# A change to a kernel

A Trainium2 kernel in raw Bass. Each change is traced through the code before it is run; then its result is given, and at the end why.

## The inputs

From the reference program:

~~~python
D_MODEL = 1024
BATCH = 1
SEQ = 512
DEPTH = 1
DEC_BATCH = 8
DEC_SEQ = 1
PAST_LEN = 4096
PAGE_SIZE = 128
GDN_HEADS = 4
GDN_DK = 128
GDN_DV = 128
CONV_W = 4
CHUNK = 64
MLA_HEADS = 4
Q_LORA = 384
KV_LORA = 256
QK_NOPE = 128
QK_ROPE = 64
V_HEAD = 128
ROPE_THETA = 10000.0
Q_BLOCK = 128
MEM_TOKENS = 256
MEM_HEADS = 4
MEM_HD = 128
D_FF = -(-8 * D_MODEL // (3 * 256)) * 256
EPS = 1e-6
GDN_QK = GDN_HEADS * GDN_DK
GDN_V = GDN_HEADS * GDN_DV
CONV_DIM = 2 * GDN_QK + GDN_V
MLA_QDIM = MLA_HEADS * (QK_NOPE + QK_ROPE)
MLA_KVDIM = MLA_HEADS * (QK_NOPE + V_HEAD)
MLA_SCALE = (QK_NOPE + QK_ROPE) ** -0.5
MEM_DIM = MEM_HEADS * MEM_HD
MIX_OUT = GDN_V + MLA_HEADS * V_HEAD
IN_SPLITS = (CONV_DIM, CONV_DIM + GDN_V, CONV_DIM + GDN_V + GDN_HEADS,
             CONV_DIM + GDN_V + 2 * GDN_HEADS, CONV_DIM + GDN_V + 2 * GDN_HEADS + Q_LORA)
IN_DIM = IN_SPLITS[-1] + KV_LORA + QK_ROPE
kernel_name = 'hybrid_gdn_mla_mem_decoder_step'
F32 = jnp.float32
~~~

The reference program's inputs, by name, type and shape:

~~~text
x_prompt: float32 [1, 512, 1024]
x_sample: float32 [8, 1, 1024]
cache_mla_ckv: float32 [1, 320, 128, 256]
cache_mla_kpe: float32 [1, 320, 128, 64]
cache_mem_k: float32 [1, 8, 256, 4, 128]
cache_mem_v: float32 [1, 8, 256, 4, 128]
state_gdn_S: float32 [1, 8, 4, 128, 128]
state_gdn_conv: float32 [1, 8, 3, 1536]
page_table: int32 [8, 32]
mem_prompt: float32 [1, 256, 1024]
norm_mix_g: float32 [1, 1024]
w_in: float32 [1, 1024, 2760]
gdn_conv_w: float32 [1, 4, 1536]
gdn_A_log: float32 [1, 4]
gdn_dt_bias: float32 [1, 4]
gdn_out_norm_g: float32 [1, 128]
mla_q_a_norm_g: float32 [1, 384]
mla_w_q_b: float32 [1, 384, 768]
mla_kv_a_norm_g: float32 [1, 256]
mla_w_kv_b: float32 [1, 256, 1024]
mla_qn_nope_g: float32 [1, 128]
mla_qn_rope_g: float32 [1, 64]
mla_kn_nope_g: float32 [1, 128]
mla_kn_rope_g: float32 [1, 64]
w_mix_out: float32 [1, 1024, 1024]
norm_mem_g: float32 [1, 1024]
mem_wq: float32 [1, 1024, 512]
mem_wk: float32 [1, 1024, 512]
mem_wv: float32 [1, 1024, 512]
mem_wo: float32 [1, 512, 1024]
mem_qn_g: float32 [1, 128]
mem_kn_g: float32 [1, 128]
norm_ffn_g: float32 [1, 1024]
ffn_w_gate: float32 [1, 1024, 2816]
ffn_w_up: float32 [1, 1024, 2816]
ffn_w_down: float32 [1, 2816, 1024]
~~~

## The kernel

This version passes the check below. Parts that the changes do not touch are left out, as marked.

~~~python
import concourse.bass as bass
from concourse import mybir
from contextlib import ExitStack
import numpy as np
F32 = mybir.dt.float32
F32R = mybir.dt.float32r
I32 = mybir.dt.int32
ALU = mybir.AluOpType
ACT = mybir.ActivationFunctionType
AX = mybir.AxisListType.X
RMAX = bass.bass_isa.ReduceOp.max
P = 128
# ... lines 13 to 16 left out
NB = 8
# ... lines 18 to 20 left out
H = 4
# ... lines 22 to 24 left out
CONV = 3 * H * HD
NCC = CONV // P
TAPS = 4
QL = 384
KL = 256
RO = 64
HALF = RO // 2
PAGES = 32
# ... lines 33 to 39 left out
MLA_SCALE = (HD + RO) ** -0.5
MEM_SCALE = HD ** -0.5
LEVELS = 6
TAIL = 2 * H + QL + KL + RO
# ... lines 44 to 78 left out
    def __init__(self, eng, sem, at=0):
        self.eng, self.sem, self.n = eng, sem, at
# ... lines 81 to 91 left out
def build_in(nc, io, ctx):
    names = {}
    def sem(name):
        if name not in names:
            names[name] = nc.alloc_semaphore(name=name)
        return names[name]
# ... lines 98 to 101 left out
    def sb(name, shape, dt=F32):
        return ctx.enter_context(nc.sbuf_tensor(name, shape, dt))
    bank = [ctx.enter_context(nc.psum_tensor(f"bank{i}", [P, 512], F32)) for i in range(8)]
# ... lines 105 to 118 left out
    table = sb("table", [1, NB * PAGES], I32)
# ... lines 120 to 122 left out
    arena = sb("arena", [P, ARENA])
# ... lines 124 to 127 left out
    def at(off, *dims, p=P):
        n = 1
        for d in dims:
            n *= d
        assert off + n <= ARENA, (off, dims)
        v = arena[0:p, off:off + n]
        if len(dims) == 2:
            v = v.rearrange("p (a b) -> p a b", a=dims[0])
        if len(dims) == 3:
            v = v.rearrange("p (a b c) -> p a b c", a=dims[0], b=dims[1])
        return v
    def bc(ap, *shape):
        return ap.broadcast_to(list(shape))
# ... lines 141 to 165 left out
    A_QNT = 16448
    A_QPT = 18528
    A_KNT = 33068
    A_V = 35116
    keep = sb("keep", [P, 724])
    qabs = keep[:, 0:64].rearrange("p (b k h) -> p b k h", b=NB, k=2)
    qps = keep[0:RO, 64:96].rearrange("p (b h) -> p b h", b=NB)
# ... lines 173 to 196 left out
    def norm_transpose(tag, xs, gain, dst, ready, extra_sync=None):
# ... lines 198 to 203 left out
        with nc.Block() as block:
# ... lines 205 to 209 left out
            def _(act):
                st = Steps(act, sem(f"nt_act_{tag}"))
                for i, (x, rows, loaded) in enumerate(xs):
# ... lines 213 to 215 left out
                    st(nc.scalar.activation(ssq[0:rows, i:i + 1], ssq[0:rows, i:i + 1], ACT.Ln, scale=1.0 / DM, bias=eps[0:rows, :]))
# ... lines 217 to 251 left out
    eps = sb("eps", [P, 1])
# ... lines 253 to 259 left out
    small_in = sem("small_in")
    eps_set = sem("eps_set")
    with nc.Block() as block:
        @block.vector
        def _(dve):
            nc.vector.memset(eps[:], EPS).then_inc(eps_set, 1)
            nc.vector.memset(keep[:], 0.0).then_inc(eps_set, 1)
            nc.vector.memset(at(A_QKV, NCC, TAPS - 1 + T)[:, :, 0:TAPS - 1], 0.0).then_inc(eps_set, 1)
    def stage1_loads(sp):
# ... lines 269 to 274 left out
        sp.dma_start(at(A_TAILW, KD, TAIL), w_in[:, :, CONV + H * HD:CONV + H * HD + TAIL]).then_inc(tail_in, 16)
# ... lines 276 to 279 left out
        for dst, name, n in ((g_mem, "norm_mem_g", KD), (g_ffn, "norm_ffn_g", KD), (g_qa, "mla_q_a_norm_g", 3),
                             (g_qn, "mla_qn_nope_g", 1), (g_kn, "mla_kn_nope_g", 1), (g_mq, "mem_qn_g", 1),
                             (g_out, "gdn_out_norm_g", 1)):
            sp.dma_start(dst, gain_col(name, n), allow_slow_non_contiguous=True).then_inc(small_in, 16)
        for dst, name in ((r_kv, "mla_kv_a_norm_g"), (r_qr, "mla_qn_rope_g"), (r_kr, "mla_kn_rope_g"),
                          (r_mk, "mem_kn_g"), (r_qn, "mla_qn_nope_g"), (r_kn, "mla_kn_nope_g"), (r_mq, "mem_qn_g")):
            sp.dma_start(dst, gain_row(name)).then_inc(small_in, 16)
        sp.dma_start(alog, gain_row("gdn_A_log")).then_inc(small_in, 16)
        sp.dma_start(dtb, gain_row("gdn_dt_bias")).then_inc(small_in, 16)
        sp.dma_start(table[:], io["page_table"].rearrange("b n -> (b n)").partition_broadcast(1)).then_inc(small_in, 16)
    SMALL_IN = 16 * 17
# ... lines 291 to 299 left out
    kv = at(A_KV, NTA, KL + RO)
# ... lines 301 to 311 left out
    with nc.Block() as block:
        @block.sync
        def _(sp):
            with sp.Fori(1, 4) as i:
                for s in range(4):
                    sp.wait_ge(pj_done, i * 4 + (s - 3))
                    sp.dma_start(ring[s], w_in[:, :, bass.ds(i * 512 + s * P, P)]).then_inc(ring_in[s], 16)
        @block.tensor
        def _(pe):
            pe.wait_ge(tail_in, 48)
            for n, (t, a) in enumerate(TAILS):
                rows = P if t < NT else NB
                lo, wd = ((0, 2 * H + QL), (2 * H + QL, KL + RO))[a]
# ... lines 325 to 332 left out
            with pe.Fori(0, 4) as i:
# ... lines 334 to 344 left out
        def _(act):
# ... lines 346 to 357 left out
            with act.Fori(0, 3) as i:
                for s in range(4):
                    evacuate(i, s, qkv[:, bass.ds(i * 4 + s, 1), 3:3 + T].rearrange("p a t -> p (a t)"),
                             qkvs[:, bass.ds(i * 4 + s, 1), :].rearrange("p a t -> p (a t)"))
# ... lines 362 to 367 left out
        def _(dve):
# ... lines 369 to 375 left out
            for n, (t, a) in enumerate(TAILS):
                rows = P if t < NT else NB
                dve.wait_ge(tp_done, n + 1)
                if a:
                    nc.vector.tensor_copy(kv[0:rows, t, :], bank[n % 4][0:rows, 0:KL + RO]).then_inc(tp_free, 1)
# ... lines 381 to 391 left out
            with dve.Fori(1, 4) as i:
                for s in range(4):
                    split_low(i, s)
    q = at(A_Q, NTA * H, HD + RO)
# ... lines 396 to 398 left out
    qnT = at(A_QNT, H, TA)
    qpT = at(A_QPT, H, TA, p=RO)
    knT = at(A_KNT, H, T)
    vP = at(A_V, NT, H * HD)
    kpT = at(A_QA, T, p=RO)
# ... lines 404 to 413 left out
    WIDTH = [QL, KL, RO, HD, RO, HD]
    with nc.Block() as block:
        @block.scalar
        def _(act):
            st = Steps(act, sem("s3_act"))
            for g in range(2):
                for n in range(3 * g, 3 * g + 3):
                    m, w = NORMS[n], WIDTH[n]
                    act.wait_ge(s3_ss, n + 1)
                    st(nc.scalar.activation(sums3[n], sums3[n], ACT.Ln, scale=1.0 / w, bias=eps[:]))
# ... lines 424 to 426 left out
        def _(dve):
# ... lines 428 to 438 left out
            def rope(v, m, cos, sin):
                x1, x2 = v[:, :, :, 0:HALF], v[:, :, :, HALF:RO]
# ... lines 441 to 450 left out
            dve.wait_ge(small_in, SMALL_IN)
            squares(0, qa)
            squares(1, kv[:, :, 0:KL])
            squares(2, kv[:, :, KL:KL + RO])
            divide(0, qa).then_inc(s3_qa, 1)
            st(divide(1, kv[:, :, 0:KL]))
            st(nc.vector.tensor_tensor(kv[:, :, 0:KL], kv[:, :, 0:KL], row(r_kv, P, NTA, KL), ALU.mult))
            st(divide(2, kv[:, :, KL:KL + RO]))
            st(nc.vector.tensor_tensor(kv[:, :, KL:KL + RO], kv[:, :, KL:KL + RO], row(r_kr, P, NTA, RO), ALU.mult))
            rope(kv[:, :, KL:KL + RO].unsqueeze(2), 1, angles(C_COS, 1), angles(C_SIN, 1)).then_inc(s3_c, 1)
# ... lines 461 to 484 left out
            st(nc.vector.tensor_copy(kpT, bank[5][0:RO, :]))
            k4 = kk.rearrange("p t (h w) -> p (t h) w", h=H)
            qr = q[:, :, HD:HD + RO]
# ... lines 488 to 492 left out
            st(nc.vector.tensor_tensor(qr, qr, row(r_qr, P, NTA * H, RO), ALU.mult))
# ... lines 494 to 504 left out
            st(nc.vector.tensor_tensor(b8, qs[:, :, HD:HD + RO], row(kv[0:NB, NT, KL:KL + RO], NB, H, RO), ALU.mult))
# ... lines 506 to 512 left out
            st(nc.vector.tensor_copy(cnew[0:NB, :], kv[0:NB, NT, 0:KL]))
            dve.wait_ge(s3_t, 8)
            nc.vector.tensor_scalar(qnT[:, :, T:TA], b3(7, H, NB), g_qn, None, ALU.mult)
            nc.vector.tensor_copy(qpT[:, :, T:TA], b3(7, H, NB, p=RO, at=64)).then_inc(s3_e, 1)
            for h in range(H):
# ... lines 518 to 520 left out
                nc.vector.tensor_copy(qpT[:, h, 0:T], bank[4][0:RO, :]).then_inc(s3_e, 1)
# ... lines 522 to 534 left out
        def _(pe):
# ... lines 536 to 547 left out
            for t in range(NT):
                last = turn(bank[5][0:RO, t * P:(t + 1) * P], kv[:, t, KL:KL + RO], P)
# ... lines 550 to 571 left out
            for h in range(H):
                turn(bank[7][:, h * NB:(h + 1) * NB], q[0:NB, NT * H + h, 0:HD], NB)
                last = turn(bank[7][0:RO, 64 + h * NB:64 + (h + 1) * NB], q[0:NB, NT * H + h, HD:HD + RO], NB)
            last.then_inc(s3_t, 1)
            for h in range(H):
# ... lines 577 to 583 left out
                for t in range(NT):
                    last = turn(bank[4][0:RO, t * P:(t + 1) * P], q[:, t * H + h, HD:HD + RO], P)
# ... lines 586 to 605 left out
        def _(sp):
            sp.wait_ge(s3_c, 1)
            for o, (lo, w) in (("ckv", (0, KL)), ("kpe", (KL, RO))):
# ... lines 609 to 611 left out
    def attention(tag, qT_of, kT_of, v_of, keys_of, scale, dst_of, rope_of=None, causal=False, base=0, beside=None):
# ... lines 613 to 617 left out
        a_s, a_mx, a_exp, a_pn, a_pt, a_pte, a_o, a_oe = (sem(f"{tag}_{x}") for x in (
            "scored", "bias", "exp", "normed", "turned", "turned_taken", "out", "out_taken"))
        with nc.Block() as block:
# ... lines 621 to 658 left out
                        last.then_inc(a_o, 1)
            @block.scalar
            def _(act):
                exp_only(act)
                for n in range(n_items + 1):
                    if n < n_items:
                        nk = keys_of(items[n][1]) * P
                        act.wait_ge(a_mx, n + 1)
                        if n >= 2:
                            act.wait_ge(a_pt, n - 1)
                        nc.scalar.activation(prob[:, n % 2, 0:nk], bank[n % 2][:, 0:nk], ACT.Exp, bias=nbias[:, n % 2:n % 2 + 1],
                                             scale=scale, accum_out=total[:, n % 2:n % 2 + 1]).then_inc(a_exp, 1)
                    m = n - 1
                    if m >= 0:
                        nk = keys_of(items[m][1]) * P
                        act.wait_ge(a_pt, m + 1)
                        if m >= 2:
                            act.wait_ge(a_o, m - 1)
                        nc.scalar.activation(probT[:, m % 2, 0:nk], bank[2 + m % 2][:, 0:nk], ACT.Copy).then_inc(a_pte, 1)
            @block.vector
            def _(dve):
                st = Steps(dve, sem(f"{tag}_dve"))
                for n in range(n_items + 2):
                    if n < n_items:
                        t = items[n][1]
                        nk = keys_of(t) * P
                        dve.wait_ge(a_s, n + 1)
                        if causal:
                            diag = bank[n % 2][:, nk - P:nk]
                            st(nc.vector.tensor_tensor(diag, diag, con[:, C_CAUS:C_CAUS + P], ALU.add))
                        if n >= 2:
                            dve.wait_ge(a_exp, n - 1)
                        st(nc.vector.tensor_reduce(nbias[:, n % 2:n % 2 + 1], bank[n % 2][:, 0:nk], AX, ALU.max))
                        nc.vector.tensor_scalar(nbias[:, n % 2:n % 2 + 1], nbias[:, n % 2:n % 2 + 1], -scale, None, ALU.mult).then_inc(a_mx, 1)
                    m = n - 1
                    if 0 <= m < n_items:
                        nk = keys_of(items[m][1]) * P
                        dve.wait_ge(a_exp, m + 1)
                        st(nc.vector.reciprocal(total[:, m % 2:m % 2 + 1], total[:, m % 2:m % 2 + 1]))
                        nc.vector.tensor_scalar(prob[:, m % 2, 0:nk], prob[:, m % 2, 0:nk], total[:, m % 2:m % 2 + 1], None, ALU.mult).then_inc(a_pn, 1)
                    m = n - 2
                    if 0 <= m < n_items:
                        h, t = items[m]
                        dve.wait_ge(a_o, m + 1)
                        nc.vector.tensor_copy(dst_of(h, t), bank[4 + m % 2][:, 0:P]).then_inc(a_oe, 1)
                    if beside:
                        beside.step(dve, n, n_items)
    A_CV, A_S4 = 0, 10500
    cv = at(A_CV, NCC, T)
    cw48, cw = at(A_S4 + 40, P, p=TAPS * NCC), at(A_S4 + 168, TAPS, NCC)
    conv_in, conv_turned, conv_done = sem("conv_weights_in"), sem("conv_weights_turned"), sem("conv_chunk")
    conv_chain = sem("conv_dve")
    CONV_STEPS = [(c + d, t) for c in range(0, NCC, 2) for t in range(TAPS) for d in range(2)]
    class Convolution:
        @staticmethod
        def loads(sp):
            sp.dma_start(cw48, io["gdn_conv_w"].rearrange("o w (c p) -> (o w c) p", p=P)).then_inc(conv_in, 16)
        @staticmethod
        def turn(pe):
            pe.wait_ge(conv_in, 16)
            nc.tensor.transpose(bank[7][:, 0:TAPS * NCC], cw48, ident[0:TAPS * NCC, 0:TAPS * NCC]).then_inc(conv_turned, 1)
        @staticmethod
        def step(dve, n, of):
            if n == 0:
                dve.wait_ge(conv_turned, 1)
                nc.vector.tensor_copy(cw, b3(7, TAPS, NCC)).then_inc(conv_chain, 1)
            each = -(-len(CONV_STEPS) // of)
            for m, (c, t) in enumerate(CONV_STEPS):
                if not n * each <= m < (n + 1) * each:
                    continue
                dve.wait_ge(conv_chain, max(m, 1))
                w = cw[:, t, c:c + 1]
                if t == 0:
                    ins = nc.vector.tensor_scalar(cv[:, c, :], qkv[:, c, t:t + T], w, None, ALU.mult)
                else:
                    ins = nc.vector.scalar_tensor_tensor(cv[:, c, :], qkv[:, c, t:t + T], w, cv[:, c, :], ALU.mult, ALU.add)
                ins.then_inc(conv_chain, 1)
            if n == of - 1:
                dve.wait_ge(conv_chain, len(CONV_STEPS) + 1)
                dve.sem_inc(conv_done, 1)
# ... lines 739 to 744 stand in the diff
    dT = at(A_DT, NCH * H, CH, p=CH)
    dA = at(A_DA, NCH * H, CH, p=CH)
    GN = (NCH + 1) * H
    def gs(n, m=GN, p=CH):
        return at(A_GS + n * GN, m, p=p)
    beta, gate, bexp, edec, etail = (gs(n) for n in range(5))
    elast = gs(5, NCH * H, p=P)
    tmp1, tmp2 = gs(6), at(A_S4, GN, p=CH)
    cprev = at(A_S4 + 216, CONV, p=(TAPS - 1) * NB)
    ctap = at(A_S4 + 1752, NCC, NB * TAPS)
    ctap4 = ctap.rearrange("p c (b t) -> p c b t", t=TAPS)
    gtri = at(A_S4 + 2200, NCH * H, CH, p=CH)
# ... lines 757 to 763 stand in the diff
        "product", "taken", "squared", "norms", "conv", "silu", "gates", "gate_functions"))
    with nc.Block() as block:
        @block.sync
        def _(sp):
            sp.dma_start(cprev, io["state_gdn_conv"].rearrange("o b w c -> (o b w) c")).then_inc(f_in, 16)
            sp.dma_start(io["s_conv"][0, :, 0:TAPS - 2, :], io["state_gdn_conv"][0, :, 1:TAPS - 1, :]).then_inc(f_out, 16)
# ... lines 770 to 775 stand in the diff
            pe.wait_ge(f_in, 16)
            for c in range(NCC):
                last = nc.tensor.transpose(bank[1][:, c * 24:(c + 1) * 24], cprev[:, c * P:(c + 1) * P], ident[0:24, 0:24])
            last.then_inc(f_pe, 1)
            for c in range(NCC):
                nc.tensor.transpose(bank[2 + c // 4][0:3, (c % 4) * P:(c % 4 + 1) * P], qkv[:, c, T:T + 3], ident)
                last = nc.tensor.transpose(bank[5 + c // 4][0:NB, (c % 4) * P:(c % 4 + 1) * P], qkvs[:, c, :], ident)
            last.then_inc(f_pe, 1)
            pe.wait_ge(f_g, 2)
            pe.wait_ge(f_ev, 7)
            nc.tensor.matmul(bank[0][0:CH, 0:32], tri, gate[:, 0:32], start=True, stop=True)
            nc.tensor.matmul(bank[0][:, 64:96], ones[0:CH, :], gate[:, 0:32], start=True, stop=True).then_inc(f_pe, 1)
            pe.wait_ge(f_g, 3)
            for n in range(4):
                last = nc.tensor.matmul(bank[1 + n][0:CH, :], ones[0:CH, 0:CH], gtri[:, 8 * n:8 * n + 8, :].rearrange("p a b -> p (a b)"), start=True, stop=True)
            last.then_inc(f_pe, 1)
            for c in range(2 * H):
                pe.wait_ge(f_ss, c + 1)
                if c == 0:
                    pe.wait_ge(f_g, 4)
                if c == 7:
                    pe.wait_ge(sem("feat_ln"), 1)
                nc.tensor.matmul(bank[c % 7][:], ones, sqr[:, c % 2, :], start=True, stop=True).then_inc(f_pe, 1)
            pe.wait_ge(f_ss, 2 * H + 1)
            nc.tensor.matmul(bank[7][:, 0:64], ones, ssml[:, 0:64], start=True, stop=True).then_inc(f_pe, 1)
        @block.scalar
        def _(act):
            st = Steps(act, sem("feat_act"))
            b_, a_ = ba[0:CH, :, 0:H], ba[0:CH, :, H:2 * H]
            t1 = tmp1.rearrange("p (c h) -> p c h", h=H)
            nc.scalar.activation(beta.rearrange("p (c h) -> p c h", h=H), b_, ACT.Exp, scale=-1.0).then_inc(f_ga, 1)
            nc.scalar.activation(alog, alog, ACT.Exp).then_inc(f_ga, 1)
            act.wait_ge(f_g, 1)
            st(nc.scalar.activation(tmp1, tmp1, ACT.Exp))
            nc.scalar.activation(tmp1, tmp1, ACT.Ln, bias=1.0).then_inc(f_ga, 1)
            nc.scalar.activation(zS[:], zraw, ACT.Silu).then_inc(f_sil, 1)
            act.wait_ge(conv_done, 1)
            for c in range(NCC):
                nc.scalar.activation(cv[:, c, :], cv[:, c, :], ACT.Silu).then_inc(f_sil, 1)
            act.wait_ge(f_cv, 1)
            nc.scalar.activation(convs, convs, ACT.Silu).then_inc(f_sil, 1)
            exp_only(act)
            act.wait_ge(f_pe, 3)
            st(nc.scalar.activation(edec[:, 0:32], bank[0][0:CH, 0:32], ACT.Exp))
            nc.scalar.activation(elast, bank[0][:, 64:96], ACT.Exp).then_inc(f_ga, 1)
            act.wait_ge(f_g, 4)
            nc.scalar.activation(etail[:, 0:32], etail[:, 0:32], ACT.Exp)
            nc.scalar.activation(gbs[:, 1, :], gate[0:NB, 32:36], ACT.Exp)
            nc.scalar.activation(dT, dT, ACT.Exp)
            nc.scalar.activation(dA, dA, ACT.Exp).then_inc(f_ga, 1)
# ... lines 826 to 836 stand in the diff
            st = Steps(dve, sem("feat_dve"))
            t1, t2 = (v.rearrange("p (c h) -> p c h", h=H) for v in (tmp1, tmp2))
            st(nc.vector.tensor_tensor(t1, ba[0:CH, :, H:2 * H], row(dtb[0:CH, :], CH, NCH + 1, H), ALU.add))
            st(nc.vector.tensor_scalar(tmp2, tmp1, 0.0, None, ALU.max))
            nc.vector.scalar_tensor_tensor(tmp1, tmp2, -2.0, tmp1, ALU.mult, ALU.add).then_inc(f_g, 1)
            dve.wait_ge(f_ga, 1)
            st(nc.vector.tensor_scalar(beta, beta, 1.0, None, ALU.add))
            st(nc.vector.reciprocal(beta, beta))
            dve.wait_ge(f_ga, 3)
            st(nc.vector.tensor_tensor(tmp1, tmp1, tmp2, ALU.add))
            st(nc.vector.tensor_tensor(t1, t1, row(alog[0:CH, :], CH, NCH + 1, H), ALU.mult))
            nc.vector.tensor_scalar(gate, tmp1, -1.0, None, ALU.mult).then_inc(f_g, 1)
            st(nc.vector.tensor_copy(gbs[:, 0, :], beta[0:NB, 32:36]))
            dve.wait_ge(f_pe, 1)
            for t in range(TAPS - 1):
                last = nc.vector.tensor_copy(ctap4[:, :, :, t], bank[1][:, 0:288].rearrange("p (c b t) -> p c b t", c=NCC, t=3)[:, :, :, t])
            last.then_inc(f_ev, 1)
            st(nc.vector.tensor_copy(ctap4[:, :, :, TAPS - 1], qkvs))
            dve.wait_ge(f_ev, 1)
            st(nc.vector.tensor_tensor(ctap4, ctap4, bc(cw.rearrange("p t c -> p c t").unsqueeze(2), P, NCC, NB, TAPS), ALU.mult))
            nc.vector.tensor_reduce(convs, ctap4, AX, ALU.add).then_inc(f_cv, 1)
            dve.wait_ge(f_pe, 2)
            for n in range(3):
                nc.vector.tensor_copy(cvo[:, n * 512:(n + 1) * 512], bank[2 + n][0:3, :]).then_inc(f_ev, 1)
                nc.vector.tensor_copy(cso[:, n * 512:(n + 1) * 512], bank[5 + n][0:NB, :]).then_inc(f_ev, 1)
            dve.wait_ge(f_g, 2)
            nc.vector.tensor_tensor(gtri, col(gate[:, 0:32], CH, 32, CH), row(tri, CH, 32, CH), ALU.mult).then_inc(f_g, 1)
            dve.wait_ge(f_ga, 4)
            nc.vector.tensor_tensor(bexp[:, 0:32], beta[:, 0:32], edec[:, 0:32], ALU.mult)
            st(nc.vector.tensor_copy(tmp2[:, 0:32], bank[0][0:CH, 0:32]))
            st(nc.vector.tensor_tensor(etail[:, 0:32], bank[0][0:CH, 64:96], tmp2[:, 0:32], ALU.subtract))
            dve.wait_ge(f_pe, 4)
            for n in range(4):
                st(nc.vector.tensor_tensor(dT[:, 8 * n:8 * n + 8, :], b3(1 + n, 8, CH, p=CH), col(tmp2[:, 8 * n:8 * n + 8], CH, 8, CH), ALU.subtract))
            st(nc.vector.tensor_scalar(dA, dT, -1.0, 0.0, ALU.mult, ALU.min))
            nc.vector.tensor_scalar(dT, dT, 0.0, None, ALU.min).then_inc(f_g, 1)
            dve.wait_ge(f_ga, 5)
            st(nc.vector.tensor_tensor(dT, dT, row(tri, CH, 32, CH), ALU.mult))
            st(nc.vector.tensor_tensor(dA, dA, row(con[0:CH, C_STR:C_STR + CH], CH, 32, CH), ALU.mult))
            st(nc.vector.tensor_tensor(dA, dA, col(beta[:, 0:32], CH, 32, CH), ALU.mult))
            dve.wait_ge(f_sil, 1)
            st(nc.vector.tensor_scalar(zS[:], zS[:], g_out, None, ALU.mult))
            for c in range(2 * H):
                dve.wait_ge(f_sil, c + 2)
                if c >= 2:
                    dve.wait_ge(f_pe, 4 + c - 1)
                nc.vector.tensor_tensor(sqr[:, c % 2, :], cv[:, c, :], cv[:, c, :], ALU.mult).then_inc(f_ss, 1)
            dve.wait_ge(f_sil, NCC + 2)
            s3 = ssml[:, 0:64].rearrange("p (c b) -> p c b", b=NB)
            r3 = ssml[:, 64:128].rearrange("p (c b) -> p c b", b=NB)
            nc.vector.tensor_tensor(s3, convs[:, 0:8, :], convs[:, 0:8, :], ALU.mult).then_inc(f_ss, 1)
            for c in range(2 * H):
                dve.wait_ge(f_rs, c + 1)
                nc.vector.scalar_tensor_tensor(cv[:, c, :], lnt[:, c, :], HD ** -0.5 if c < H else 1.0, cv[:, c, :], ALU.mult, ALU.mult)
            dve.wait_ge(f_rs, 2 * H + 1)
# ... lines 892 to 900 stand in the diff
    nope = [at(A_L + 1280 + n * 128, PAGES, H) for n in range(2)]
    quads = at(A_L + 1536, KL)
    prob = at(A_L + 1792, PAGES + 1, H)
    score = at(A_L + 1924, PAGES + 1, H)
    ssq = [at(A_L + 2056 + n * 128, PAGES, H) for n in range(2)]
    pmax = at(A_L + 2312, 12)
    qpcur = [at(A_L + 2324 + n * 8, 2 * H) for n in range(2)]
    A_R = A_L + 2340
    turned = [rounded(f"turned{n}", A_R + n * 512, 512) for n in range(2)]
    WQ = 2 * HD + 2 * H
    wka = rounded("wka", A_R + 1024, 4 * WQ)
    wkb = rounded("wkb", A_R + 1024 + 4 * WQ, 4 * 2 * HD)
    qsplit = rounded("qsplit", A_R + 1024 + 4 * WQ + 1024, 2 * 64)
    A_WV = A_R + 2048 + 4 * WQ + 128
    wvv = at(A_WV, 2, H * HD)
    wka4 = wka[:].rearrange("p (s k w) -> p s k w", s=2, k=2)
    wkb4 = wkb[:].rearrange("p (s k w) -> p s k w", s=2, k=2)
    qsplit5 = qsplit[:].rearrange("p (s b k h) -> p s b k h", s=2, b=NB, k=2)
    A_D = A_WV + 1024
    cb = at(A_D, NCC, CH)
    ktok = at(A_D + 768, 2, H * HD, p=CH)
    vb = at(A_D + 1792, H * HD, p=CH)
    osq = vb
    amat = at(A_D + 2304, H, CH, p=CH)
    mlev = amat
    attn = at(A_D + 2560, H, CH, p=CH)
    alev = at(A_D + 2816, LEVELS, H * CH, p=CH)
    o1 = at(A_D + 2816, H * HD, p=CH)
    vnew = at(A_D + 3328, H * HD, p=CH)
    xx = at(A_D + 4352, 2 * H, CH, p=CH)
    wneg = at(A_D + 4864, H, CH)
    state = at(A_D + 5120, H * HD)
# ... lines 933 to 943 stand in the diff
        "rstd", "maximum", "maximum_all", "bias", "exp", "values", "quadrants", "latent_sum", "latent"))
    g_cb, g_kt, g_k, g_vt, g_vb, g_aq, g_am, g_as, g_l0, g_m, g_d, g_w, g_we, g_vn, g_vne, g_qs, g_o1, g_av, g_rs, g_ss, g_on, g_kv, g_st, g_ot, g_y = (
        sem(f"gdn_{x}") for x in ("chunk", "k_turned", "k_scaled", "v_turned", "v_scaled", "products", "masked", "levels", "first",
                                  "level_m", "level_d", "w", "w_taken", "v_new", "v_new_taken", "q_state", "q_state_scaled",
                                  "attn_v", "out_rstd", "out_squares", "out_normed", "k_v", "state", "out_turned", "out"))
    g_x = [sem(f"gdn_inverse_{n}") for n in range(LEVELS)]
    g_me = [sem(f"gdn_level_m_taken_{n}") for n in range(LEVELS - 1)]
    PAGE_CREDIT = 2
    def page_done(g):
        return g + (1 + PAGE_CREDIT)
    def page_free(g):
        return g + (PAGE_CREDIT - 1)
    SLOT_SOFT, SLOT_MAX, SLOT_EXP, SLOT_PV = 0, 1, 3, 6
    PV_PER = 4
    PV_SLOTS = -(-(PAGES + 1) // PV_PER)
    SLOT_QD = SLOT_PV + PV_SLOTS
    S_K, S_V, S_A, S_L0 = 0, 1, 2, 4
    S_LVL = [(6 + 2 * n, 7 + 2 * n) for n in range(LEVELS - 1)]
    S_W, S_U, S_Q, S_O, S_S, S_OT = 17, 19, 20, 22, 23, 26
    p_w = sem("weights_split")
    with nc.Block() as block:
        @block.sync
        def _(sp):
            sp.wait_ge(p_w, 1)
            sp.dma_start(qpair[0:RO, :, 0, :], qps).then_inc(sem("pair_in"), 16)
            sp.dma_start(qpair[RO:P, :, 1, :], qps).then_inc(sem("pair_in"), 16)
            sp.wait_ge(sem("pair_in"), 32)
        @block.vector
        def _(dve):
            st = Steps(dve, sem("prelude_dve"))
            nc.vector.memset(qpair, 0.0).then_inc(p_w, 1)
            for k in range(2):
                raw = w3[:, k, :, :]
                for n, (dst, lo, hd) in enumerate(((wka4, H, 0), (wkb4, 0, 2))):
                    hi_v = dst[:, 0, k, lo:lo + 2 * HD].rearrange("p (h w) -> p h w", h=2)
                    lo_v = dst[:, 1, k, lo:lo + 2 * HD].rearrange("p (h w) -> p h w", h=2)
                    st(nc.vector.tensor_copy(hi_v, raw[:, hd:hd + 2, 0:HD]))
                    st(nc.vector.tensor_tensor(lo_v, raw[:, hd:hd + 2, 0:HD], hi_v.bitcast(F32), ALU.subtract))
                st(nc.vector.tensor_copy(wvv[:, k, :].rearrange("p (h w) -> p h w", h=H), raw[:, :, HD:2 * HD]))
            st(nc.vector.tensor_copy(qsplit5[:, 0, :, :, :].rearrange("p b k h -> p (b k h)"), keep[:, 0:64]))
            st(nc.vector.tensor_tensor(qsplit5[:, 1, :, :, :].rearrange("p b k h -> p (b k h)"), keep[:, 0:64],
                                       qsplit5[:, 0, :, :, :].rearrange("p b k h -> p (b k h)").bitcast(F32), ALU.subtract))
            for v in (bank[0], bank[1], bank[4], bank[5], cpage[1], ssq[1], nope[1], state, lat, score):
                nc.vector.memset(v[:], 0.0)
            dve.sem_inc(loop_ready, 1)
            dve.sem_inc(p_e, PAGE_CREDIT)
            dve.sem_inc(p_r, PAGE_CREDIT)
            dve.sem_inc(g_st, 1)
            dve.sem_inc(g_y, 1)
            dve.sem_inc(b_lat, 1)
        @block.scalar
        def _(act):
            exp_only(act)
            act.sem_inc(p_qa, 1)
            act.sem_inc(p_qb, 1)
        @block.tensor
        def _(pe):
            pe.sem_inc(p_kb, PAGE_CREDIT)
            pe.sem_inc(b_pv, 1)
            pe.sem_inc(g_qs, 1)
# ... lines 1004 to 1018 stand in the diff
                g = i * (2 * PAGES) + (r * PAGES + n)
                if n % GROUP == 0:
                    pe.wait_ge(c_in[r][n // GROUP], i * (32 * GROUP) + 32 * GROUP)
                pe.wait_ge(p_e, page_free(g))
                b = bank[n % 2]
                if n % 2 == 0:
                    nc.tensor.transpose(b[:, 2 * P:3 * P], kpage[r][:, n:n + 2, :].rearrange("p n w -> p (n w)"), ident)
                nc.tensor.transpose(b[:, 0:P], cpage[r][:, n, 0:P], ident)
                nc.tensor.transpose(b[:, P:2 * P], cpage[r][:, n, P:2 * P], ident).then_inc(p_t, 1)
            def page_products(i, r, n):
                g = i * (2 * PAGES) + (r * PAGES + n)
                pe.wait_ge(p_e, page_done(g))
                t = turned[n % 2]
                if n == 0:
                    pe.wait_ge(p_cur, 2 * i + (r + 1))
                    pe.wait_ge(b_lat, 2 * i + (r + 1))
                cols = slice(0, 2 * HD + H) if r == 0 else slice(H, WQ)
                for a, (dst, w4, cl, done, free) in enumerate(((bank[2][:, 0:2 * HD + H], wka4, cols, p_ka, p_qa),
                                                               (bank[3][:, 0:2 * HD], wkb4, slice(0, 2 * HD), p_kb, p_qb))):
                    pe.wait_ge(free, g + 1)
                    if a == 1 and n % 2 == 1:
                        nc.tensor.matmul(bank[4 + r][:, (n - 1) * H:(n + 1) * H], kturn[n // 2 % 2], qpcur[r], start=True, stop=True)
                    for m, (part, k, wpart) in enumerate(SPLIT):
                        last = nc.tensor.matmul(dst, t[:, (2 * part + k) * P:(2 * part + k + 1) * P], w4[:, wpart, k, cl],
                                                start=(m == 0), stop=(m == len(SPLIT) - 1))
                    last.then_inc(done, 1)
            def values(m, q, part):
                lo, hi = part * PV_PER, min((part + 1) * PV_PER, PAGES + 1)
                if part == 0:
                    constant_wait(pe)
                    pe.wait_ge(b_exp, m * H + H)
                for n in range(lo, hi):
                    g = 32 * (n % 4)
                    src = cpage[q][:, n, :] if n < PAGES else cnew
                    last = nc.tensor.matmul(bank[4 + q][g:g + H, 0:KL], prob[:, n, :], src, start=(n < 4), stop=(n > PAGES - 4))
                if hi == PAGES + 1:
                    last.then_inc(b_pv, 1)
            def latent(m, q):
                constant_wait(pe)
                pe.wait_ge(b_qd, m + 1)
                for k in range(2):
                    last = nc.tensor.matmul(bank[4 + q][:, KL + k * H:KL + (k + 1) * H], quads[:, k * P:(k + 1) * P], con[:, C_SEL:C_SEL + H],
                                            start=True, stop=True)
                last.then_inc(b_la, 1)
            def gdn(slot, c):
                if slot == S_K:
                    constant_wait(pe)
                    pe.wait_ge(g_cb, c + 1)
                    pe.wait_ge(g_st, c + 1)
                    for h in range(H):
                        last = nc.tensor.transpose(G0[0:CH, h * HD:(h + 1) * HD], cb[:, H + h, :], ident)
                    last.then_inc(g_kt, 1)
                if slot == S_V:
                    constant_wait(pe)
                    pe.wait_ge(g_y, c + 1)
                    for h in range(H):
                        last = nc.tensor.transpose(G1[0:CH, h * HD:(h + 1) * HD], cb[:, 2 * H + h, :], ident)
                    last.then_inc(g_vt, 1)
                if slot == S_A:
                    pe.wait_ge(g_k, c + 1)
                    for h in range(H):
                        nc.tensor.matmul(G0[0:CH, h * CH:(h + 1) * CH], cb[:, H + h, :], cb[:, H + h, :], start=True, stop=True)
                    for h in range(H):
                        last = nc.tensor.matmul(G0[0:CH, 256 + h * CH:256 + (h + 1) * CH], cb[:, H + h, :], cb[:, h, :], start=True, stop=True)
                    last.then_inc(g_aq, 1)
                if slot == S_L0:
                    constant_wait(pe)
                    pe.wait_ge(g_as, c + 1)
                    pe.wait_ge(g_vb, c + 1)
                    for h in range(H):
                        last = nc.tensor.matmul(G1[0:CH, h * CH:(h + 1) * CH], alev[:, 0, h * CH:(h + 1) * CH], ident[0:CH, 0:CH], start=True, stop=True)
                    last.then_inc(g_l0, 1)
                for n, (sm, sd) in enumerate(S_LVL):
                    if slot == sm:
                        constant_wait(pe)
                        pe.wait_ge(g_x[n], c + 1)
                        for h in range(H):
                            last = nc.tensor.matmul(G1[0:CH, 256 + h * CH:256 + (h + 1) * CH], alev[:, n + 1, h * CH:(h + 1) * CH], xx[:, h, :], start=True, stop=True)
                        last.then_inc(g_m, 1)
                    if slot == sd:
# ... lines 1099 to 1139 left out
            with pe.Fori(0, NB // 2) as i:
                for r in range(2):
                    b = 2 * i + r
                    turn_page(i, r, 0)
                    for n in range(PAGES):
                        if n + 1 < PAGES:
# ... lines 1146 to 1156 left out
        def _(act):
            def soften(slot, m, q):
                if slot == SLOT_SOFT:
                    act.wait_ge(p_r, m * PAGES + PAGE_CREDIT)
                    nc.scalar.activation(ssq[q][:], ssq[q][:], ACT.Ln, scale=1.0 / HD, bias=eps[:]).then_inc(sem("soft_ln"), 1)
                    act.wait_ge(sem("soft_ln"), m + 1)
                    nc.scalar.activation(ssq[q][:], ssq[q][:], ACT.Exp, scale=-0.5).then_inc(b_rs, 1)
                if slot == SLOT_EXP:
                    act.wait_ge(b_nb, m + 1)
                    act.wait_ge(b_pv, m + 1)
                    for h in range(H):
                        nc.scalar.activation(prob[:, :, h], score[:, :, h], ACT.Exp, bias=pmax[:, 8 + h:9 + h], scale=MLA_SCALE,
                                             accum_out=rsum[:, bass.ds(m, 1), h]).then_inc(b_exp, 1)
            def gdn(slot, c):
# ... lines 1171 to 1180 left out
                if slot == S_O + 1:
                    act.wait_ge(g_ss, c + 1)
                    nc.scalar.activation(osm[:, 0:4], osm[:, 0:4], ACT.Ln, scale=1.0 / HD, bias=eps[0:CH, :]).then_inc(sem("gdn_ln"), 1)
                    act.wait_ge(sem("gdn_ln"), c + 1)
                    nc.scalar.activation(osm[:, 4:8], osm[:, 0:4], ACT.Exp, scale=-0.5).then_inc(g_rs, 1)
            with act.Fori(0, NB // 2) as i:
                for r in range(2):
                    b = 2 * i + r
                    for n in range(PAGES):
                        g = i * (2 * PAGES) + (r * PAGES + n)
# ... lines 1191 to 1202 left out
        def _(pool):
# ... lines 1204 to 1207 left out
            with pool.Fori(0, NB // 2) as i:
                for r in range(2):
# ... lines 1210 to 1212 left out
                    for part in range(2):
                        nc.gpsimd.tensor_copy(wka4[:, part, :, q_at:q_at + H],
                                              qsplit5[:, part, bass.ds(b, 1), :, :].rearrange("p a k h -> p (a k) h").bitcast(F32))
                    nc.gpsimd.tensor_copy(qpcur[r], qpair[:, bass.ds(b, 1), :, :].rearrange("p a b h -> p (a b h)")).then_inc(p_cur, 1)
                    nc.gpsimd.tensor_copy(cb, cv[:, :, bass.ds(b * CH, CH)]).then_inc(g_cb, 1)
# ... lines 1218 to 1225 left out
        def _(dve):
            def soften(slot, m, q):
                if slot == SLOT_MAX:
                    dve.wait_ge(b_rs, m + 1)
                    dve.wait_ge(p_qa, m * PAGES + 1)
                    st = sem("soft_dve")
                    pe_ = bank[4 + q][:, 0:128].rearrange("p (n h) -> p n h", h=H)
                    nc.vector.tensor_tensor(score[:, 0:PAGES, :], nope[q], ssq[q][:], ALU.mult).then_inc(st, 1)
                    dve.wait_ge(st, 2 * m + 1)
                    nc.vector.tensor_tensor(score[:, 0:PAGES, :], pe_, score[:, 0:PAGES, :], ALU.add)
                    nc.vector.tensor_copy(score[:, PAGES, :], snew_of(m)).then_inc(st, 1)
# ... lines 1237 to 1241 left out
                if slot == SLOT_QD:
                    dve.wait_ge(b_pv, m + 2)
                    nc.vector.tensor_copy(quads, bank[4 + q][:, 0:KL]).then_inc(b_qd, 1)
                if slot == SLOT_QD + 2:
                    dve.wait_ge(b_la, m + 1)
                    nc.vector.tensor_copy(lat[:, :, :, bass.ds(m, 1)].rearrange("p k h b -> p k (h b)"),
                                          bank[4 + q][:, KL:KL + 2 * H].rearrange("p (k h) -> p k h", k=2)).then_inc(b_lat, 1)
            def snew_of(m):
                return snew9[:, bass.ds(m, 1), :].rearrange("p b h -> p (b h)")
            def gs4(v, c):
                return v[:, bass.ds(c * H, H)]
            def gdn(slot, c):
# ... lines 1254 to 1263 left out
                if slot == S_A:
                    dve.wait_ge(g_aq, c + 1)
                    nc.vector.tensor_tensor(amat, G0[0:CH, 0:256].rearrange("p (h w) -> p h w", h=H), dA[:, bass.ds(c * H, H), :], ALU.mult)
                    nc.vector.tensor_tensor(attn, G0[0:CH, 256:512].rearrange("p (h w) -> p h w", h=H), dT[:, bass.ds(c * H, H), :], ALU.mult).then_inc(g_am, 1)
# ... lines 1268 to 1290 left out
                if slot == S_S:
                    dve.wait_ge(g_kv, c + 1)
                    s4 = state.rearrange("p (h w) -> p h w", h=H)
                    nc.vector.tensor_tensor(s4, s4, col(elast[:, bass.ds(c * H, H)], P, H, HD), ALU.mult).then_inc(chain, 1)
# ... lines 1295 to 1300 left out
                if slot == S_OT:
                    dve.wait_ge(g_ot, c + 1)
                    nc.vector.tensor_tensor(yT[:, 0:H, bass.ds(c * CH, CH)], G1[:, 0:256].rearrange("p (h w) -> p h w", h=H),
                                            zS[:, :, bass.ds(c * CH, CH)], ALU.mult).then_inc(g_y, 1)
            def take(i, r, n):
                g = i * (2 * PAGES) + (r * PAGES + n)
# ... lines 1307 to 1309 left out
                nc.vector.tensor_copy(t[:, 0:KL], bank[n % 2][:, 0:KL]).then_inc(sem("page_high"), 1)
                if n % 2 == 0:
                    nc.vector.tensor_copy(kturn[n // 2 % 2], bank[n % 2][:, KL:KL + P])
                dve.wait_ge(sem("page_high"), g + 1)
                nc.vector.tensor_tensor(t[:, KL:2 * KL], bank[n % 2][:, 0:KL], t[:, 0:KL].bitcast(F32), ALU.subtract).then_inc(p_e, 1)
            with dve.Fori(0, NB // 2) as i:
                for r in range(2):
                    b = 2 * i + r
                    take(i, r, 0)
                    for n in range(PAGES):
                        g = i * (2 * PAGES) + (r * PAGES + n)
                        if n + 1 < PAGES:
# ... lines 1322 to 1366 left out
    class Project:
# ... lines 1368 to 1395 left out
        def inverse_norm(self, act, t):
# ... lines 1397 to 1401 left out
            nc.scalar.activation(ssq, ssq, ACT.Ln, scale=1.0 / DM, bias=eps[0:rows, :]).then_inc(self.chain, 1)
# ... lines 1403 to 1424 left out
    with nc.Block() as block:
# ... lines 1426 to 1509 left out
        def _(act):
# ... lines 1511 to 1513 left out
            st(nc.scalar.activation(s6, bank[2][:, 128:128 + SB], ACT.Ln, scale=1.0 / HD, bias=eps[:]))
# ... lines 1515 to 1518 left out
            st(nc.scalar.activation(mstat[:, 8:16], mstat[:, 0:8], ACT.Ln, scale=1.0 / HD, bias=eps[:]))
# ... lines 1520 to 1605 left out
    with nc.Block() as block:
# ... lines 1607 to 1629 left out
        def _(act):
# ... lines 1631 to 1633 left out
            st(nc.scalar.activation(stats[:, 32:52], stats[:, 0:20], ACT.Ln, scale=1.0 / HD, bias=eps[:]))
# ... lines 1635 to 1816 left out
    with nc.Block() as block:
        @block.sync
        def _(sp):
            with sp.Fori(1, NF // 2) as i:
                for s in range(4):
                    sp.wait_ge(f_p, i * 2 + (s // 2 - 1))
                    sp.dma_start(fring[s], (wg, wu)[s % 2][:, :, bass.ds(i * (2 * P) + s // 2 * P, P)]).then_inc(fr_in[s], 16)
        @block.tensor
        def _(pe):
            pe.wait_ge(f_hl, 2)
            with pe.Fori(0, NF // 2) as i:
# ... lines 1828 to 1839 left out
        def _(act):
# ... lines 1841 to 1854 left out
            with act.Fori(0, NF // 2 - 1) as i:
# ... lines 1856 to 1866 left out
        def _(dve):
# ... lines 1868 to 1871 left out
            def chunk(i, c):
                dve.wait_ge(f_s, i * 2 + (c + 1))
                f = bass.ds(i * 2 + c, 1) if not isinstance(i, int) else slice(i * 2 + c, i * 2 + c + 1)
# ... lines 1875 to 1886 left out
            with dve.Fori(0, NF // 2 - 1) as i:
# ... lines 1888 to 1907 left out
    with nc.Block() as block:
        @block.sync
        def _(sp):
            def load(i, n):
                sp.wait_ge(e_p, i * 4 + (n + 1))
                cols = bass.ds(i * (2 * P) + (2 + n // 2) * P, P)
                sp.dma_start(down_raw[n], wd[:, n % 2 * KQ:(n % 2 + 1) * KQ, cols]).then_inc(d_in[n], 16)
            def store(i, c):
                cols = bass.ds(i * (2 * P) + c * P, P)
# ... lines 1917 to 1922 left out
            with sp.Fori(0, KD // 2 - 2) as i:
# ... lines 1924 to 1937 left out
        def _(pe):
# ... lines 1939 to 1959 left out
            with pe.Fori(0, KD // 2 - 1) as i:
# ... lines 1961 to 1969 left out
        def _(act):
# ... lines 1971 to 1990 left out
            with act.Fori(0, KD // 2 - 1) as i:
# ... lines 1992 to 2000 left out
        def _(dve):
# ... lines 2002 to 2005 left out
            def add(i, c):
                cols = bass.ds(i * (2 * P) + c * P, P)
# ... lines 2008 to 2026 left out
            with dve.Fori(0, KD // 2 - 1) as i:
# ... lines 2028 to 2035 left out
OUTS = {"y_prompt": (1, T, DM), "y_sample": (NB, 1, DM), "p_ckv": (1, 1, T, KL), "p_kpe": (1, 1, T, RO),
        "p_mem_k": (1, 1, MEM, H, HD), "p_mem_v": (1, 1, MEM, H, HD), "p_S": (1, 1, H, HD, HD), "p_conv": (1, 1, TAPS - 1, CONV),
        "s_ckv": (1, NB, 1, KL), "s_kpe": (1, NB, 1, RO), "s_S": (1, NB, H, HD, HD), "s_conv": (1, NB, TAPS - 1, CONV)}
def kernel(**inputs):
# ... lines 2040 to 2044 left out
    arrays, io = {}, {}
    for name, value in list(inputs.items()) + [("constants", constant_table(PAGES * PG))]:
        a = _np.ascontiguousarray(value)
        arrays[f"in_{name}"] = a
        io[name] = nc.dram_tensor(f"in_{name}", a.shape, _mybir.dt.from_np(a.dtype), kind="ExternalInput").ap()
    for name, shape in OUTS.items():
        io[name] = nc.dram_tensor(f"out_{name}", shape, F32, kind="ExternalOutput").ap()
# ... lines 2052 to 2054 left out
~~~

## The check

Each version is built for the chip and then run in the instruction-level simulator with its race detector on. The run must end, and the outputs must be finite and agree with the reference within bounds. A version can fail by a data race, a semaphore race, a deadlock, NaN or inf, wrong values, a read of memory that it has not written, or a refusal by the build. The simulator fills memory that was never written with NaN and refuses most reads of bytes that still belong to an earlier tile.

## Change 1, to the kernel above

~~~diff
--- before.py
+++ after.py
@@ -739,6 +739,18 @@
     attention("mla", lambda h: qnT[:, h, :], lambda h: knT[:, h, :], lambda kt, h: vP[:, kt, h * HD:(h + 1) * HD],
               lambda t: t + 1, MLA_SCALE, lambda h, t: yT[:, H + h, t * P:(t + 1) * P],
               rope_of=lambda h: (qpT[:, h, :], kpT), causal=True, base=6144, beside=Convolution)
+    A_C = 10500
+    cpage = [at(A_C + (1 - r) * 8192, PAGES, KL) for r in range(2)]
+    kpage = [at(A_C + 16384 + r * 2048, PAGES, RO) for r in range(2)]
+    GROUP = 4
+    c_in = [[nc.alloc_semaphore(name=f"pages_in_{r}_{g}") for g in range(PAGES // GROUP)] for r in range(2)]
+    def load_pages(sp, i, r):
+        for g in range(PAGES // GROUP):
+            for n in range(g * GROUP, (g + 1) * GROUP):
+                phys = sp.value_load(table[0:1, bass.ds(i * (2 * PAGES) + (r * PAGES + n), 1)], min_val=0,
+                                     max_val=io["cache_mla_ckv"].shape[1] - 1)
+                sp.dma_start(cpage[r][:, n, :], io["cache_mla_ckv"][0, bass.ds(phys, 1), :, :].rearrange("a p c -> (a p) c")).then_inc(c_in[r][g], 16)
+                sp.dma_start(kpage[r][:, n, :], io["cache_mla_kpe"][0, bass.ds(phys, 1), :, :].rearrange("a p c -> (a p) c")).then_inc(c_in[r][g], 16)
     A_DT = 6144
     A_DA = 8192
     A_GS = 10240
@@ -757,7 +769,7 @@
     sqr = at(A_S4 + 4300, 2, 512)
     ssml = at(A_S4 + 5324, 128)
     cvo = at(A_QNT, CONV, p=TAPS - 1)
-    cso = at(A_QNT + CONV, CONV, p=NB)
+    cso = at(A_V + 2048, CONV, p=NB)
     lnt = at(A_KNT, 2 * H, 512)
     f_in, f_out = sem("feat_in"), sem("feat_out")
     f_pe, f_ev, f_ss, f_rs, f_cv, f_sil, f_g, f_ga = (sem(f"feat_{x}") for x in (
@@ -770,6 +782,8 @@
             sp.wait_ge(f_ev, 7)
             sp.dma_start(io["p_conv"].rearrange("o b w c -> (o b w) c"), cvo).then_inc(f_out, 16)
             sp.dma_start(io["s_conv"][0, :, TAPS - 2, :], cso).then_inc(f_out, 16)
+            sp.wait_ge(small_in, SMALL_IN)
+            load_pages(sp, 0, 0)
             sp.wait_ge(f_out, 48)
         @block.tensor
         def _(pe):
@@ -826,11 +840,11 @@
             for c in range(2 * H):
                 act.wait_ge(f_pe, 4 + c + 1)
                 nc.scalar.activation(lnt[:, c, :], bank[c % 7][:], ACT.Ln, bias=eps[:]).then_inc(sem("feat_ln"), 1)
+            act.wait_ge(f_pe, 4 + 2 * H + 1)
+            st(nc.scalar.activation(ssml[:, 64:128], bank[7][:, 0:64], ACT.Ln, bias=eps[:]))
             for c in range(2 * H):
                 act.wait_ge(sem("feat_ln"), c + 1)
                 nc.scalar.activation(lnt[:, c, :], lnt[:, c, :], ACT.Exp, scale=-0.5).then_inc(f_rs, 1)
-            act.wait_ge(f_pe, 4 + 2 * H + 1)
-            st(nc.scalar.activation(ssml[:, 64:128], bank[7][:, 0:64], ACT.Ln, bias=eps[:]))
             nc.scalar.activation(ssml[:, 64:128], ssml[:, 64:128], ACT.Exp, scale=-0.5).then_inc(f_rs, 1)
         @block.vector
         def _(dve):
@@ -892,9 +906,6 @@
             nc.vector.scalar_tensor_tensor(convs[:, 0:H, :], r3[:, 0:H, :], HD ** -0.5, convs[:, 0:H, :], ALU.mult, ALU.mult)
             nc.vector.tensor_tensor(convs[:, H:2 * H, :], r3[:, H:2 * H, :], convs[:, H:2 * H, :], ALU.mult)
     recycle()
-    A_C = 10500
-    cpage = [at(A_C + r * 8192, PAGES, KL) for r in range(2)]
-    kpage = [at(A_C + 16384 + r * 2048, PAGES, RO) for r in range(2)]
     A_L = A_C + 20480
     kturn = [at(A_L + n * 128, 128) for n in range(2)]
     square = [at(A_L + 256 + n * 512, 512) for n in range(2)]
@@ -933,11 +944,9 @@
     assert A_D + 5632 <= ARENA, A_D + 5632
     G0, G1 = bank[6], bank[7]
     w3 = wkv.rearrange("p k (h w) -> p k h w", h=H)
-    GROUP = 4
     loop_ready = sem("loop_ready")
     def constant_wait(eng):
         eng.wait_ge(loop_ready, 1)
-    c_in = [[sem(f"pages_in_{r}_{g}") for g in range(PAGES // GROUP)] for r in range(2)]
     p_t, p_e, p_ka, p_kb, p_qa, p_qb, p_r, p_cur = (sem(f"page_{x}") for x in (
         "turned", "taken", "keys_a", "keys_b", "squared_a", "squared_b", "summed", "queries"))
     b_rs, b_mx, b_all, b_nb, b_exp, b_pv, b_qd, b_la, b_lat = (sem(f"soft_{x}") for x in (
@@ -1004,15 +1013,11 @@
     with nc.Block() as block:
         @block.sync
         def _(sp):
-            with sp.Fori(0, NB // 2) as i:
+            load_pages(sp, 0, 1)
+            with sp.Fori(1, NB // 2) as i:
                 for r in range(2):
                     sp.wait_ge(b_pv, 2 * i + (r + 1))
-                    for g in range(PAGES // GROUP):
-                        for n in range(g * GROUP, (g + 1) * GROUP):
-                            phys = sp.value_load(table[0:1, bass.ds(i * (2 * PAGES) + (r * PAGES + n), 1)], min_val=0,
-                                                 max_val=io["cache_mla_ckv"].shape[1] - 1)
-                            sp.dma_start(cpage[r][:, n, :], io["cache_mla_ckv"][0, bass.ds(phys, 1), :, :].rearrange("a p c -> (a p) c")).then_inc(c_in[r][g], 16)
-                            sp.dma_start(kpage[r][:, n, :], io["cache_mla_kpe"][0, bass.ds(phys, 1), :, :].rearrange("a p c -> (a p) c")).then_inc(c_in[r][g], 16)
+                    load_pages(sp, i, r)
         @block.tensor
         def _(pe):
             def turn_page(i, r, n):
~~~

### Trace

1. Diff in order.
 - `A_C`, `cpage`, `kpage`, `GROUP`, `c_in` and a new `load_pages(sp, i, r)` move ahead of the feature stage. The two `cpage` halves swap, and `c_in` now comes from `nc.alloc_semaphore`.
 - `cso` moves from `A_QNT + CONV` to `A_V + 2048`.
 - The feature block's sync engine gains `sp.wait_ge(small_in, SMALL_IN)` and `load_pages(sp, 0, 0)`.
 - ScalarE: the `ssml` Ln, reading `bank[7]`, moves ahead of the Exp loop.
 - The old definitions of `cpage`, `kpage`, `GROUP` and `c_in` are removed.
 - Main loop sync: `load_pages(sp, 0, 1)` with no wait, then `Fori(1, NB // 2)` with the old `b_pv` waits.

2. Arena offsets. `cpage[1]` covers 10500..18692, `cpage[0]` 18692..26884, `kpage[0]` 26884..28932 and `kpage[1]` 28932..30980. `A_L` stays 10500 + 20480 = 30980, so nothing placed after it moves. The total is unchanged.

3. Does the early load of `cpage[0]` hit feature scratch? `cprev` is 10716..12252, `ctap` starts at 12252, `gtri` is 12700..14748, `sqr` 14800..15824, `ssml` 15824..15952 and `cvo` 16448..17984. All end below 18692. `lnt` is 33068..37164, above 28932. The old `cso`, 17984..19520, would have overlapped, and the new one at 37164..38700 starts exactly where `lnt` and `vP` end. These named buffers are clear.

4. The load also covers `qpT` (18528..20608), which was last read in the attention block, before this block begins. `qkv`, `qkvs`, `ba` and `zraw` have unprinted addresses. The load follows `sp.wait_ge(f_ev, 7)`. Six of those counts come after DVE's `f_pe` 2 wait, so the `qkv` and `qkvs` transposes have been read by then. The Silu read of `zraw` carries only `f_sil`, which sync never waits on. Whether `zraw` lies in 18692..28932 is decided in left-out lines, and so is whether 37164..38700 is free.

5. Table reads. `table` is loaded with `small_in`, which `sp.wait_ge(small_in, SMALL_IN)` covers before `value_load`. With i = 0, r = 0 the indices are 0..31, and with r = 1 they are 32..63, inside the 256 entries.

6. Counts on `c_in`. One group is 4 pages times 2 DMAs times 16 = 128. PE waits for `i * 128 + 128`: 128 for i = 0, 256 for i = 1, 512 for i = 3. Each semaphore gets one batch before or at the loop's start and three in `Fori(1, 4)`, 512 in all. The early increments cross `recycle()`. `c_in` is not in `names`, which is the dictionary that `sem` fills, so it looks outside the recycled set. The body of `recycle` is not printed.

7. ScalarE reorder. `act.wait_ge(f_pe, 13)` needs the ninth post-`f_pe` 4 product, which waits for `f_ss` 9. DVE issues that after `f_sil` 14 and before its first `f_rs` wait, so no cycle forms. The `sqr` writes wait on `f_pe` only. The eighth matmul's reuse of `bank[0]` waits for `feat_ln` 1, given before this point. The final Exp follows the Ln through `st`. This hunk holds.

8. Main loop waits. The removed first trip had `sp.wait_ge(b_pv, 2 * i + (r + 1))`: for i = 0 that is 1 at r = 0 and 2 at r = 1. The prelude gives `pe.sem_inc(b_pv, 1)`, so the r = 0 wait passed at once, while r = 1 needed one real `last.then_inc(b_pv, 1)` from `values`. The change drops the second. Which `values` call supplied it, and did it read `cpage[1]`?

9. Index of the first `values` call. `soften` at `SLOT_SOFT` waits `p_r` for `m * PAGES + PAGE_CREDIT`. For m = 0 that is 2, exactly the preseeded `dve.sem_inc(p_r, PAGE_CREDIT)`; for m = 1 it is 34, all pages of batch 0. So m = 0 waits for no page and is a dummy round run beside batch 0, and m = 1 is batch 0. The name `snew9`, indexed by m, and `b_lat` preseeded to 1 against page 0's wait of `2 * i + (r + 1)` = 1 agree with nine rounds.

10. Buffers of the dummy. The prelude zeroes `cpage[1], ssq[1], nope[1]`, `bank[5]` and `score`. DMA would fill `cpage[1]` before any real use, so that memset only serves a read of it ahead of the load: m = 0 has q = 1. Then `src = cpage[q][:, n, :]` is read by 32 matmuls per head group during batch 0. Old waits match: m = 0 done gives `b_pv` 2 and frees `cpage[1]`; m = 1 (batch 0, `cpage[0]`) done gives 3, which is the wait at i = 1, r = 0. The loop lines calling `values` are left out, but this arithmetic fixes the pairing.

11. Does another line order the new load after that read? `values` waits for `constant_wait` and `b_exp` at `m * H + H` = 4, and never for `c_in[1]`. Sync issues `load_pages(sp, 0, 1)` at block start with no wait. The dummy runs from `SLOT_PV` = 6 on, while 64 DMAs are in flight into 10500..18692 and `kpage[1]`. The Trainium skill on DMA gives the completion semaphore as the available order, and says that an issuing engine must wait before it issues a dependent DMA. Nothing orders the write of `cpage[1]` against PE's read.

12. Effect on values. The dummy's result goes to slot 0 of `lat` and `rsum`, probably discarded, so numbers may well survive; the race detector still sees a DMA write and a PE read of the same bytes.

13. Other hazards of this load: within a group the two `cpage` and `kpage` streams touch disjoint bytes, and the prelude's memset of `cpage[1]` ends with its block. From i = 1 on, the waits 3, 4, 5, ... are unchanged.

14. Weighing. The unordered `cpage[1]` load against the dummy `values(0, 1, ...)` is present on every schedule. The possible `zraw` overlap is open and would also be a race. No deadlock or build refusal is visible. The forecast is a data race on `cpage[1]` in the first trip of the page loop.

Verdict before the run: it fails with a data race (chance of passing: 13 in 100).

### Result

The version failed with a data race.

~~~text
RaceCondition: Single-core race (core 0)
READ(arena) without proper synchronization with prior op WRITE(arena) that updates pages_in_1_0 to 16, but this READ only waited on pages_in_1_0 >= 0. The prior op is SDMA packets on HWDGE queue of SP (qSPDynamicHW) engines 0,1,2,3,4,5,6,7,8,9,10,11,12,13,14,15 (#118 on engine 0).
Prior Instruction I-2884 :  SP DMACopy out=[dt.float32@arena_set+10500:[[43300, 128], [1, 256]], R64[SP_bcreg0_lo:SP_bcreg0_hi]] in=[dt.float32@in_cache_mla_ckv_set:R[SP_tmp_2882][[256, 128], [1, 256]], R64[SP_bcreg0_lo:SP_bcreg0_hi]] queue=qSPDynamicHW mode=Copy oob_is_err=True cce_op=AluOpType.bypass single_packet=False ant_dge_precooked=True  update:S[pages_in_1_0]+=16
Current Instruction I-5304 :  PE Matmult wait:S[soft_exp]>=R[PE_tmp_5301] out=[dt.float32@bank5_set:[[512, 4], [1, 256]]] in=[dt.float32@arena_set+10500:[[43300, 128], [1, 256]], dt.float32@arena_set+32772:[[43300, 128], [1, 4]]] start_tensor_calc=True stop_tensor_calc=False tile_size=(128, 32) tile_position=(0, 0) 
~~~

## Trying a fix

Step 11 found it: the write to `arena` at 10500 counted by `pages_in_1_0` is page 0 of `load_pages(sp, 0, 1)`; the `Matmult` into `bank5` is the dummy `values` call. The repair restores the dropped wait for `b_pv` 2, before that load only.

~~~diff
--- before.py
+++ after.py
@@ -1014,4 +1014,5 @@
         @block.sync
         def _(sp):
+            sp.wait_ge(b_pv, 2)
             load_pages(sp, 0, 1)
             with sp.Fori(1, NB // 2) as i:
~~~

The prelude gives `b_pv` 1, so 2 arrives only with the dummy's last matmul, after every read of `cpage[1]`. The dummy needs no page of `cpage[1]`, and the kernel before the change had the same wait, so a deadlock is unlikely. `c_in` counts stay 128 per batch. The early `cpage[0]` load stays; its unprinted neighbours remain a risk, lessened because the run reached the page loop before the race was reported. Chance of passing: 89 in 100.

The patched version passed the check.

The pass confirms that the wait cures the fault in the simulator; the patched version was not run on a chip. It gives up starting the `cpage[1]` load before the dummy's last matmul; the early `cpage[0]` load stays. "after every read of `cpage[1]`" holds for the dummy's reads alone: later odd batches read it again.

## Why change 1 failed

A load that overwrites a buffer must follow the last read of the contents it replaces. Before the change, the first trip's wait for `b_pv` 2 kept the load of `cpage[1]` behind the dummy's reads: its increment sits on the last matmul, and the Trainium skill's page on TensorE says that matmuls complete in program order. On a chip (not run) the overlap would be real too; whether outputs suffer rests on left-out lines.

The trace in hindsight. The trace forecast the failure and its real cause; steps 8 to 11 decided it.

Step 7 is false in "The `sqr` writes wait on `f_pe` only": the same loop has `dve.wait_ge(f_sil, c + 2)`. Step 10 is false in "32 matmuls per head group": there are 32 page matmuls in all, eight in each of four partition groups, each covering all four heads.

Step 12's "probably discarded" is a guess, and the pairing in steps 9 and 10 was inferred around left-out loop lines. The second doubt, `zraw` and the new `cso` place in step 4, concerns lines that the patch leaves as they are, and the simulator reported nothing there.

To carry over. When the first trip of a prefetch is moved out of its loop, compute the semaphore value its old wait demanded for each buffer, subtract the preseeded credits, and find which reader supplied the rest, a preliminary round included.
